# A change to a kernel

A Trainium2 kernel in raw Bass. Each change is traced through the code before it is run; then its result is given, and at the end why.

## The inputs

From the reference program:

~~~python
D_MODEL = 1024
BATCH = 1
SEQ = 256
DEPTH = 2
DEC_BATCH = 8
DEC_SEQ = 1
PAST_LEN = 2048
PAGE_SIZE = 128
S5_GROUP = 16
S5_STATE = 64
S5_WIDTH = D_MODEL
S5_GROUPS = S5_WIDTH // S5_GROUP
SSD_WIDTH = D_MODEL
SSD_HEAD_DIM = 64
SSD_HEADS = SSD_WIDTH // SSD_HEAD_DIM
SSD_GROUPS = 4
SSD_HEADS_PER_GROUP = SSD_HEADS // SSD_GROUPS
SSD_STATE = 128
SSD_CONV = 4
SSD_CONV_DIM = SSD_WIDTH + 2 * SSD_GROUPS * SSD_STATE
RET_HEADS = 4
RET_QK_DIM = 128
RET_V_DIM = 256
RET_QK_WIDTH = RET_HEADS * RET_QK_DIM
RET_WIDTH = RET_HEADS * RET_V_DIM
ROPE_BASE = 10000.0
N_BRANCH = 3
D_FF = 4 * D_MODEL
CHUNK = 128
EPS = 1e-6
IN_SIZES = (S5_WIDTH, SSD_WIDTH, SSD_CONV_DIM, SSD_HEADS, RET_QK_WIDTH, RET_QK_WIDTH, RET_WIDTH, RET_WIDTH, N_BRANCH * D_MODEL)
N_IN = sum(IN_SIZES)
kernel_name = "hybrid_s5_ssd_retention_gated_decoder_step"
F32 = jnp.float32
~~~

The reference program's inputs, by name, type and shape:

~~~text
x_prompt: float32 [1, 256, 1024]
x_sample: float32 [8, 1, 1024]
state_s5_re: float32 [2, 8, 64, 64]
state_s5_im: float32 [2, 8, 64, 64]
state_ssd: float32 [2, 8, 16, 64, 128]
state_conv: float32 [2, 8, 3, 2048]
state_ret: float32 [2, 8, 4, 256, 128]
norm1_w: float32 [2, 1024]
w_in: float32 [2, 1024, 10256]
s5_a_re: float32 [2, 64, 64]
s5_a_im: float32 [2, 64, 64]
s5_log_dt: float32 [2, 64]
s5_b_re: float32 [2, 64, 64, 16]
s5_b_im: float32 [2, 64, 64, 16]
s5_c_re: float32 [2, 64, 16, 64]
s5_c_im: float32 [2, 64, 16, 64]
s5_d: float32 [2, 1024]
w_s5_out: float32 [2, 1024, 2048]
ssd_conv_w: float32 [2, 4, 2048]
ssd_conv_b: float32 [2, 2048]
ssd_dt_bias: float32 [2, 16]
ssd_a_log: float32 [2, 16]
ssd_d: float32 [2, 16]
ssd_norm_w: float32 [2, 1024]
w_ssd_out: float32 [2, 1024, 1024]
w_ret_out: float32 [2, 1024, 1024]
w_out: float32 [2, 1024, 1024]
norm2_w: float32 [2, 1024]
w_mlp_up: float32 [2, 1024, 4096]
w_mlp_down: float32 [2, 4096, 1024]
final_norm_w: float32 [1024]
~~~

## The kernel

This version passes the check below. Parts that the changes do not touch are left out, as marked.

~~~python
import math
from contextlib import ExitStack
import numpy as np
import concourse.bass as bass
from concourse import mybir
F32 = mybir.dt.float32
ALU = mybir.AluOpType
ACT = mybir.ActivationFunctionType
P = 128
D_MODEL = 1024
SEQ = 256
DEPTH = 2
SAMPLES = 8
PAST_LEN = 2048
TOK = SEQ + SAMPLES
NB = D_MODEL // P
D_FF = 4096
S5_GROUPS, S5_STATE, S5_CH = 64, 64, 16
PAIRS = S5_GROUPS // 2
LIFT = 4
CHUNKS = SEQ // LIFT
HEADS, HEAD_DIM, SSD_G, SSD_N = 16, 64, 4, 128
CONV_DIM = 2048
CB = CONV_DIM // P
TAPS = 4
XC_W = TAPS - 1 + SEQ + SAMPLES * TAPS
# ... lines 27 to 46 left out
def constant_table():
# ... lines 48 to 64 left out
    for h, gamma in enumerate(retention_gammas()):
# ... lines 66 to 76 left out
O_PRM = O_CONST + CONST_W
# ... lines 78 to 85 left out
O_QK = O_G + NB * TOK
O_V = O_QK + NB * TOK
O_XC = O_V + NB * TOK
O_R = O_XC + CB * XC_W
SLOTS = 1 + CHUNKS + 2 * SAMPLES
U4_W = CHUNKS + 2 * SAMPLES
O_SV = O_R
O_U4 = O_SV + SLOTS * 64
O_GW = O_U4 + PAIRS * U4_W
O_BB = O_GW + 8192
O_CT = O_BB + 1024
O_SM = O_CT + 1024
# ... lines 98 to 109 left out
SB_W = max(O_SM + 2048, O_M + NB * TOK)
O_HID = O_Z
O_RAW = O_U4
UNITS = ["u", "x0", "x1", "qk", "v", "g", "z", "s5a", "s5b", "gate0", "reto", "gate2", "gate1", "ssdo", "wo",
# ... lines 114 to 152 left out
PER_LAYER = dict(dec_in0=64, dec_in1=64, dec_in2=64, dec_in3=64, dec_out0=64, dec_out1=64, dec_out2=64, dec_out3=64,
                 gates_m=24, ssd_yz=8, scan_step=96, pair_sums=8,
                 conv_y=16, conv_t=16, conv_silu=16, gelu_arg=8, gelu_tanh=8, rope_done=8, g_silu=8, z_silu=8, exp_ready=16, exp_masked=16, wide_zero=8,
                 outer_ready=16, advanced=16, rows_out=16, picked=2, rows_in=48, spread=16)
SEMS = """square_sum vec_in s5_in b_in c_in h0_in convst_in head_in dtw_in raw_ready squares xn_ready prm_ready
    s5a_cols trig_arg trig_ready pool_zero u4_ready bd_ready tails_out pairs_joined scan_done newst_ready
# ... lines 159 to 161 left out
CONV_TANH_AT = [
    {**{("x1", 5 + i): [2 * i, 2 * i + 1] for i in range(3)}, **{("qk", b): [6 + b] for b in range(8)},
     ("v", 0): [14], ("v", 1): [15]},
    {**{("x0", 2 + k): [k] for k in range(6)}, **{("x1", b): [6 + b] for b in range(8)}, ("qk", 0): [14], ("qk", 1): [15]},
]
JOIN_AFTER = [5, 13]
def build_trunk(nc, t):
    ctx = ExitStack()
    with ctx:
        arena = ctx.enter_context(nc.sbuf_tensor("arena", [P, SB_W], F32))
        small = ctx.enter_context(nc.sbuf_tensor("small", [P, 192], F32))
# ... lines 173 to 179 left out
        def view(off, *dims, p0=0, p1=P):
            n = int(np.prod(dims))
            ap = arena[p0:p1, off:off + n]
            names = "abcd"[:len(dims)]
            if len(dims) > 1:
                ap = ap.rearrange(f"p ({' '.join(names)}) -> p {' '.join(names)}",
                                  **{k: d for k, d in zip(names, dims)})
            return ap
# ... lines 188 to 208 left out
        qk = view(O_QK, NB, TOK)
        v = view(O_V, NB, TOK)
        hid = view(O_HID, 32, TOK)
        xc = view(O_XC, CB, XC_W)
        sv = view(O_SV, SLOTS, 64)
        u4 = view(O_U4, PAIRS, U4_W)
        gw = view(O_GW, 2, PAIRS, P)
        bb = view(O_BB, 2, PAIRS, 16)
        ct = view(O_CT, 2, PAIRS, 16)
# ... lines 218 to 259 left out
        pwr = view(O_SM, 5, 2, PAIRS)
        a4r, a4i = view(O_SM + 320, 64), view(O_SM + 384, 64)
        qfac = view(O_SM + 448, 2, PAIRS)
        trig = view(O_SM + 512, 8, 2, PAIRS)
        a8w = view(O_SM + 896, 2, 64)
        s5v = view(O_SM + 1024, 4, PAIRS)
        vrow = view(O_SM + 1152, P)
        prow = view(O_SM + 1280, 4, P, p1=PAIRS)
        dtrow = view(O_SM + 1792, 2, p1=PAIRS)
        a1r, a1i = small[:, 64:128], small[:, 128:192]
        et = view(O_SM + 1024, 4, 16, 16)
        news = view(O_STOUT, 4, P)
        newp = view(O_STOUT + 512, P, p1=64)
        braw = view(O_SV + 1024, 2, PAIRS, 16)
        btmp = view(O_SV + 2048, 4, PAIRS, 16)
# ... lines 275 to 282 left out
        tailc = view(O_G + 1900, CB, 11)
# ... lines 284 to 294 left out
        picked = [small[:, 0:64], view(O_PRM + PR_VS, 64)]
# ... lines 296 to 309 left out
        with nc.Block() as block:
            @block.sync
            def _(sp):
# ... lines 313 to 326 left out
                for lyr in range(DEPTH):
                    s = of_layer[lyr]
                    for name, arr, col in (("u", "w_in", COL_U), ("x0", "w_in", COL_X), ("x1", "w_in", COL_X + 1024),
                                           ("qk", "w_in", COL_QK), ("v", "w_in", COL_V), ("g", "w_in", COL_G),
# ... lines 331 to 372 left out
            def _(pe):
# ... lines 374 to 393 left out
                def prep(lyr):
# ... lines 395 to 413 left out
                    def c_and_states():
                        pe.wait_ge(s["c_in"], 64)
                        for ri, nm in enumerate(("cre", "cim")):
# ... lines 417 to 428 left out
                        for j in range(CB):
# ... lines 430 to 441 left out
                def mixer(lyr, with_prep):
# ... lines 443 to 503 left out
                    unit("qk", xn)
# ... lines 505 to 521 left out
                    def s5_outputs(hf):
                        if hf == 0:
                            pe.wait_ge(s["scan_done"], 2)
# ... lines 525 to 545 left out
                    def sample_rows():
                        pe.wait_ge(s["picked"], PER_LAYER["picked"] * (lyr + 1))
                        o = open_fill("rows")
                        pe.transpose(o[0:64, 0:P], picked[0], ident)
                        close_fill(pe.transpose(o[0:64, P:2 * P], picked[1], ident), "rows")
# ... lines 551 to 585 left out
                    def ret_scores(hh):
                        scores(f"rs{hh}", qk[:, 4 + hh, :], qk[:, hh, :])
# ... lines 588 to 599 left out
                    pe.wait_ge(s["rope_done"], PER_LAYER["rope_done"] * lyr + 8)
                    ret_scores(0)
                    ret_scores(1)
                    for tb in range(2):
                        o = open_fill(f"rk{tb}")
                        for hh in range(4):
                            mm = pe.transpose(o[:, hh * P:(hh + 1) * P], qk[:, 4 + hh, tb * P:(tb + 1) * P], ident)
# ... lines 607 to 634 left out
                    for i, r in enumerate((DT_AC, DT_DELTA, DT_DW)):
# ... lines 636 to 642 left out
                    for i in range(4):
                        o = open_fill(f"sv{i}")
                        for j in range(4):
                            tb = i // 2
                            mm = pe.transpose(o[:, j * P:(j + 1) * P], xc[:, 4 * (i % 2) + j, tb * P:(tb + 1) * P], ident)
                        close_fill(mm, f"sv{i}")
                    for tb in range(2):
                        o = open_fill(f"sb{tb}")
                        for gg in range(4):
                            mm = pe.transpose(o[:, gg * P:(gg + 1) * P], xc[:, 8 + gg, tb * P:(tb + 1) * P], ident)
# ... lines 653 to 662 left out
                    scores("ss0", xc[:, 8, :], xc[:, 12, :])
# ... lines 664 to 676 left out
                    def in_reto(m):
                        if m > 0:
                            head_outputs(m - 1)
                        if m % 2 and m < 7:
                            gg = (m + 1) // 2
                            scores(f"ss{gg}", xc[:, 8 + gg, :], xc[:, 12 + gg, :])
# ... lines 683 to 688 left out
                    unit("ssdo", xc[:, :, 0:TOK], ready="ssd_norm")
# ... lines 690 to 763 left out
            def _(act):
# ... lines 765 to 776 left out
                def prep(lyr):
# ... lines 778 to 797 left out
                    def load_states():
                        for ri, name in enumerate(("state_s5_re", "state_s5_im")):
# ... lines 800 to 804 left out
                    def load_rest():
                        act.dma_start(convst, vec("state_conv", lyr).rearrange("b t c -> (b t) c")).then_inc(s["convst_in"], 16)
                        for i, name in enumerate(("ssd_dt_bias", "ssd_a_log", "ssd_d")):
# ... lines 808 to 827 left out
                    def keep_c_and_states():
                        for ri, nm in enumerate(("cre", "cim")):
                            for i in range(2):
                                filled(act, f"{nm}{i}")
                                src = bank(f"{nm}{i}").rearrange("p (m g c) -> p m g c", g=2, c=16)
                                copy(ct[0:64, ri, 16 * i:16 * i + 16, :], src[0:64, :, 0, :])
                                is_drained(copy(ct[64:128, ri, 16 * i:16 * i + 16, :], src[64:128, :, 1, :]), f"{nm}{i}")
# ... lines 835 to 837 left out
                        is_drained(copy(xc[:, :, TAPS - 1 + SEQ:].rearrange("p k (b t) -> p k b t", t=TAPS)[:, :, :, 0:TAPS - 1],
                                        bank("cs")[:, 0:24 * CB].rearrange("p (k b t) -> p k b t", k=CB, t=TAPS - 1)), "cs")
# ... lines 840 to 845 left out
                def mixer(lyr, with_prep):
# ... lines 847 to 863 left out
                    def xbc(k, ps):
                        copy(xc[:, k, TAPS - 1:TAPS - 1 + SEQ], ps[:, 0:SEQ])
                        copy(xc[:, k, new0:XC_W:TAPS], ps[:, SEQ:TOK])
# ... lines 867 to 879 left out
                    def qk_block(b, ps):
                        copy(qk[:, b, :], ps)
                        copy(zr[0:64, b, :], ps[64:128, :])
                        return copy(zr[64:128, b, :], ps[0:64, :])
                    def in_qk(b):
                        conv_tanh("qk", b)
# ... lines 886 to 889 left out
                    drain_unit(lyr, "qk", qk_block, before=in_qk)
# ... lines 891 to 898 left out
                    def g_block(b, ps):
                        act.wait_ge(s["rope_done"], PER_LAYER["rope_done"] * lyr + b + 1)
                        copy(g[:, b, :], ps, 0.5)
                        return tanh(zr[:, b, :], ps)
                    def keep_toeplitz(hf):
                        filled(act, f"K{hf}")
                        for j in range(4):
                            src = bank(f"K{hf}")[32 * j:32 * j + 32, :].rearrange("p (i c) -> p i c", i=4)
                            for r in range(LIFT):
                                ins = copy(toep[32 * r:32 * r + 32, j:16:4, 32 * r:P], src[:, :, 0:P - 32 * r])
                        is_drained(ins, f"K{hf}")
                    def keep_outputs(hf):
# ... lines 911 to 914 left out
                        for mm in range(4):
                            rows = slice(32 * mm, 32 * mm + 32)
# ... lines 917 to 924 left out
                    def in_g(b):
                        if b == 0:
                            act.wait_ge(s["conv_silu"], PER_LAYER["conv_silu"] * lyr + 16)
# ... lines 928 to 975 left out
                    def store_s5_states():
                        drained(act, "nss")
                        drained(act, "nsp")
                        for ri, nm in enumerate(("re", "im")):
# ... lines 980 to 1080 left out
                    def in_gate1(b):
                        if b < 4:
                            for k in (2 * b, 2 * b + 1):
                                act.wait_ge(s["ssd_yz"], PER_LAYER["ssd_yz"] * lyr + k + 1)
                                nc.scalar.activation(sq8[:, k, :], xc[:, k, 0:TOK], ACT.Square).then_inc(s["ssdsq"], 1)
# ... lines 1086 to 1088 left out
                    drain_unit(lyr, "gate1", lambda b, ps: tanh(qk[:, b, :], ps), before=in_gate1)
# ... lines 1090 to 1190 left out
            def _(dve):
# ... lines 1192 to 1203 left out
                def prep(lyr, chain):
# ... lines 1205 to 1216 left out
                    def exponents():
                        dve.wait_ge(s["trig_ready"], 1)
                        dve.wait_ge(s["s5_in"], 48)
                        for i in range(2):
                            V.tensor_tensor(prow[:, 2 + i, :].rearrange("p (g n) -> p g n", g=2),
                                            prow[:, i, :].rearrange("p (g n) -> p g n", g=2),
                                            dtrow[:, :, None].to_broadcast([PAIRS, 2, 64]), ALU.mult).then_inc(s["s5a_cols"], 1)
# ... lines 1224 to 1226 left out
                    def angles():
# ... lines 1228 to 1230 left out
                        for i, turn in enumerate((0.0, 0.25)):
# ... lines 1232 to 1286 left out
                    def input_factors():
                        dve.wait_ge(s["b_in"], 32)
                        cmul(bb[:, 0, :, :], bb[:, 1, :, :], pairwise(qfac[:, 0, :], PAIRS), pairwise(qfac[:, 1, :], PAIRS),
# ... lines 1290 to 1319 left out
                def mixer(lyr, chain, first):
                    s = of_layer[lyr]
                    bank, filled, drained, is_drained = fills_of(lyr)
                    def inverse_root(name, src, dst):
                        drained(dve, name)
                        chain.link(V.reciprocal(dst, src))
# ... lines 1326 to 1347 left out
                    for mm in range(4):
                        src = u[32 * mm:32 * mm + 32, :, :]
                        for r in range(LIFT):
                            V.tensor_copy(u4[32 * r:32 * r + 32, mm:PAIRS:4, 8:72], src[:, :, r:SEQ:LIFT])
                        V.tensor_copy(u4[0:32, mm:PAIRS:4, 0:8], src[:, :, SEQ:TOK])
                        ins = V.tensor_copy(u4[96:128, mm:PAIRS:4, 72:80], src[:, :, SEQ:TOK])
                    ins.then_inc(s["u4_ready"], 1)
                    if first:
                        for sl in range(4):
                            for r in range(LIFT):
                                slice_part(sl, r)
                            keep_slice(sl)
                    drained(dve, "cs")
                    dve.wait_ge(s["prm_ready"], 1)
                    def conv_silu(k):
                        dve.wait_ge(s["conv_t"], PER_LAYER["conv_t"] * lyr + k + 1)
                        y, th = convy[:, k % 3, 0, :], convy[:, k % 3, 1, :]
                        V.scalar_tensor_tensor(xc[:, k, 0:SEQ], th[:, 0:SEQ], 1.0, y[:, 0:SEQ], ALU.add, ALU.mult)
                        new0 = TAPS - 1 + SEQ
                        V.scalar_tensor_tensor(xc[:, k, SEQ:TOK], th[:, new0:CONV_OUT:TAPS], 1.0, y[:, new0:CONV_OUT:TAPS],
                                               ALU.add, ALU.mult).then_inc(s["conv_silu"], 1)
                    def rotary(k):
                        unit_drained(dve, lyr, "qk", k + 1)
                        cs_, sn_ = (cosq, sinq) if k < 4 else (cosk, sink)
                        chain.step(V.tensor_tensor(qk[:, k, :], qk[:, k, :], cs_, ALU.mult))
                        chain.step(V.tensor_tensor(zr[:, k, :], zr[:, k, :], sn_, ALU.mult))
                        chain.wait()
                        V.tensor_tensor(qk[:, k, :], qk[:, k, :], zr[:, k, :], ALU.add).then_inc(s["rope_done"], 1)
                    halves = lambda lo: sv[:, lo:lo + CHUNKS, :].rearrange("p (j two) (i m) -> p j two i m", two=2, i=2)
                    wide = lambda ap: ap.rearrange("p (i m) -> p i m", i=2)[:, None, :, :]
                    def add_advanced(dst, src, tmp):
                        shape = [P, src.shape[1], 2, PAIRS]
                        chain.link(V.tensor_tensor(tmp, src, wide(a4r).to_broadcast(shape), ALU.mult))
                        chain.link(V.tensor_tensor(dst, dst, tmp, ALU.add))
                        chain.link(V.tensor_tensor(tmp[:, :, ::-1, :], src, wide(a4i).to_broadcast(shape), ALU.mult))
                        return V.tensor_tensor(dst, dst, tmp, ALU.add)
                    for k in range(CB):
                        y = convy[:, k % 3, 0, :]
                        w0 = PR_CW + k
                        unit_drained(dve, lyr, "x0" if k < NB else "x1", k % NB + 1)
                        chain.link(V.tensor_scalar(y, xc[:, k, 0:CONV_OUT], prm[:, w0:w0 + 1], prm[:, PR_CB + k:PR_CB + k + 1],
                                                   ALU.mult, ALU.add))
                        for tap in range(1, TAPS):
                            wt = w0 + CB * tap
                            ins = V.scalar_tensor_tensor(y, xc[:, k, tap:tap + CONV_OUT], prm[:, wt:wt + 1], y,
                                                         ALU.mult, ALU.add)
                            if tap < TAPS - 1:
                                chain.link(ins)
                        ins.then_inc(s["conv_y"], 1)
                        if k >= 1:
                            conv_silu(k - 1)
                        if k == JOIN_AFTER[lyr]:
                            for i in range(12, 16):
                                drained(dve, f"V{i}")
                            add_advanced(halves(9)[:, :, 1], halves(9)[:, :, 0], view(O_V, CHUNKS // 2, 2, PAIRS))\
                                .then_inc(s["pairs_joined"], 1)
                    conv_silu(CB - 1)
                    def output_matrices(hf):
                        lo, hi = 16 * hf, 16 * hf + 16
                        for tau in range(5):
                            pr, pi = pairwise(pwr[:, tau, 0, lo:hi], 16), pairwise(pwr[:, tau, 1, lo:hi], 16)
                            cr, ci = ct[:, 0, lo:hi, :], ct[:, 1, lo:hi, :]
                            chain.step(V.tensor_tensor(et[:, 0, :, :], cr, pr, ALU.mult))
                            chain.step(V.tensor_tensor(et[:, 1, :, :], ci, pi, ALU.mult))
                            chain.step(V.tensor_tensor(et[:, 2, :, :], cr, pi, ALU.mult))
                            chain.step(V.tensor_tensor(et[:, 3, :, :], ci, pr, ALU.mult))
                            chain.wait()
                            for g2 in range(2):
                                hv, cc = slice(64 * g2, 64 * g2 + 64), slice(16 * g2, 16 * g2 + 16)
                                chain.step(V.tensor_tensor(eb[hv, 0, :, tau, cc], et[hv, 0, :, :], et[hv, 1, :, :],
                                                           ALU.subtract))
                                chain.step(V.scalar_tensor_tensor(eb[hv, 1, :, tau, cc], et[hv, 2, :, :], -1.0,
                                                                  et[hv, 3, :, :], ALU.mult, ALU.subtract))
                            chain.wait()
                        for g2 in range(2):
                            hv, cc = slice(64 * g2, 64 * g2 + 64), slice(16 * g2, 16 * g2 + 16)
                            for ri in range(2):
                                ins = V.tensor_copy(bblk[hv, ri, :, cc], bb[hv, ri, lo:hi, :])
                                if g2 + ri < 2:
                                    chain.step(ins)
                        ins.then_inc(s["e_ready"], 1)
                    for nm in ("cre0", "cre1", "cim0", "cim1"):
                        drained(dve, nm)
# ... lines 1431 to 1448 stand in the diff
                            .then_inc(s["g_silu"], 1)
                    for k in range(4):
                        silu_g(k)
                    filled(dve, "Y03")
                    output_matrices(1)
                    for k in range(4, NB):
                        silu_g(k)
                    def advance(n, factor):
                        b, place, queries = n % 8, n % 4, 0 if n < 8 else 4
                        dve.wait_ge(s["outer_ready"], PER_LAYER["outer_ready"] * lyr + n + 1)
                        dve.wait_ge(s[f"dec_in{place}"], PER_LAYER["dec_in0"] * lyr + 16 * (n // 4 + 1))
                        for blk in range(NB):
                            st = dec[place][:, blk, :]
                            chain.step(V.scalar_tensor_tensor(st, st, factor(blk, b), outer[:, b % 2, blk, :],
                                                              ALU.mult, ALU.add))
                        chain.wait()
                        for blk in range(NB):
                            ins = V.tensor_tensor_reduce(outer[:, b % 2, blk, :], dec[place][:, blk, :],
                                                         spread_of(n)[:, queries + blk // 2, :], 1.0, 0.0, ALU.mult, ALU.add,
                                                         ys[:, blk, b:b + 1])
                        ins.then_inc(s["advanced"], 1)
                    def ret_gamma(blk, b):
                        return gam[blk // 2]
                    def gelu_argument(k):
                        drained(dve, f"Y{k // 4}{k % 4}")
                        chain.link(V.scalar_tensor_tensor(zr[:, k, :], u[:, k, :], prm[:, PR_D + k:PR_D + k + 1], zr[:, k, :],
                                                          ALU.mult, ALU.add))
                        chain.link(V.scalar_tensor_tensor(u[:, k, :], zr[:, k, :], 0.044715, zr[:, k, :], ALU.mult, ALU.mult))
                        V.scalar_tensor_tensor(u[:, k, :], u[:, k, :], 1.0, zr[:, k, :], ALU.add, ALU.mult)\
                            .then_inc(s["gelu_arg"], 1)
                    for k in range(NB):
                        gelu_argument(k)
                    filled(dve, "dt")
                    dve.wait_ge(s["head_in"], 48)
                    X, E_, S_, DL, LA, AC, DW, RH = (dts[:, i, :] for i in range(8))
                    chain.link(V.tensor_scalar(X, bank("dt")[0:HEADS, 0:TOK], c16[0:HEADS, 0:1], None, ALU.add))
                    for p0 in (32, 64):
                        chain.link(V.tensor_tensor(X, X, bank("dt")[p0:p0 + HEADS, 0:TOK], ALU.add))
                    is_drained(V.tensor_tensor(X, X, bank("dt")[96:96 + HEADS, 0:TOK], ALU.add), "dt")
                    drained(dve, "dt")
                    chain.link(V.tensor_scalar(S_, X, -1.0, None, ALU.mult))
                    V.tensor_tensor(E_, X, S_, ALU.max).then_inc(s["dt_abs"], 1)
                    def weigh_keys(tb):
                        filled(dve, f"rk{tb}")
                        is_drained(V.tensor_tensor(btok[:, tb, :].rearrange("p (a b) -> p a b", a=4),
                                                   bank(f"rk{tb}")[:, :].rearrange("p (a b) -> p a b", a=4),
                                                   wend[:, tb, :][:, :, None].to_broadcast([P, RET_H, P]), ALU.mult), f"rk{tb}")
                    for hh in range(4):
                        filled(dve, f"rs{hh}")
                        if hh >= 2:
                            filled(dve, f"ry{hh - 2}")
                        is_drained(V.tensor_tensor(sc[:, hh % 2, :], bank(f"rs{hh}")[:, 0:SCORE_W], decay[:, hh, :], ALU.mult),
                                   f"rs{hh}")
                        if hh == 1:
                            weigh_keys(0)
                            weigh_keys(1)
                    for k in range(NB):
                        dve.wait_ge(s["gelu_tanh"], PER_LAYER["gelu_tanh"] * lyr + k + 1)
                        V.scalar_tensor_tensor(u[:, k, :], u[:, k, :], 1.0, zr[:, k, :], ALU.add, ALU.mult)\
                            .then_inc(s["gelu_done"], 1)
                    dve.wait_ge(s["dt_exp"], 1)
                    chain.link(V.tensor_scalar(S_, E_, 2.0, None, ALU.add))
                    chain.link(V.reciprocal(DL, S_))
                    chain.link(V.tensor_tensor(S_, E_, DL, ALU.mult))
                    chain.link(V.tensor_tensor(E_, S_, S_, ALU.mult))
                    chain.link(V.tensor_scalar(DL, E_, 1.0 / 17.0, None, ALU.mult))
                    for n in (15, 13, 11, 9, 7, 5, 3):
                        chain.link(V.scalar_tensor_tensor(DL, DL, 1.0 / n, E_, ALU.add, ALU.mult))
                    chain.link(V.scalar_tensor_tensor(DL, DL, 1.0, S_, ALU.add, ALU.mult))
                    chain.link(V.tensor_scalar(E_, X, 0.0, None, ALU.max))
                    chain.link(V.scalar_tensor_tensor(DL, DL, 2.0, E_, ALU.mult, ALU.add))
                    dve.wait_ge(s["alog_exp"], 1)
                    chain.link(V.tensor_scalar(LA, DL, c16[0:HEADS, 3:4], -1.0, ALU.mult, ALU.mult))
                    V.tensor_tensor_scan(AC[:, 0:SEQ], ones[0:HEADS, 0:1].to_broadcast([HEADS, SEQ]), LA[:, 0:SEQ], 0.0,
                                         ALU.mult, ALU.add).then_inc(s["acum_ready"], 1)
                    V.tensor_copy(RH[:, 0:8], DL[:, SEQ:TOK]).then_inc(s["dt_rows"], 1)
                    V.tensor_copy(RH[:, 16:17], c16[0:HEADS, 2:3]).then_inc(s["dt_rows"], 1)
                    for k in range(NB):
                        unit_drained(dve, lyr, "z", k + 1)
                        V.scalar_tensor_tensor(zg[:, k, :], m_[:, k, :], 1.0, zg[:, k, :], ALU.add, ALU.mult)\
# ... lines 1529 to 1558 left out
                    chain.step(V.tensor_tensor(vs, xc[:, 0:NB, SEQ:TOK], per_block[:, :, 0:8], ALU.mult))
                    for i in range(4):
                        filled(dve, f"sv{i}")
                        tb, half = i // 2, i % 2
                        src = bank(f"sv{i}")[:, :].rearrange("p (a b) -> p a b", a=8)
# ... lines 1564 to 1568 left out
                        V.tensor_tensor(half_of(vtok), src, weight(1), ALU.mult)
                        is_drained(V.tensor_tensor(half_of(vw), src, weight(2), ALU.mult), f"sv{i}")
# ... lines 1571 to 1579 left out
                    def log_decays(m):
# ... lines 1581 to 1583 left out
                        for h2 in range(2):
                            hd = 2 * m + h2
                            src = bank(f"sa{m}")[:, h2 * SEQ:(h2 + 1) * SEQ]
                            V.tensor_scalar(seg[:, h2, 0:SEQ], src, cols[:, hd:hd + 1], 0.0, ALU.subtract, ALU.min)
                            ins = V.tensor_scalar(seg[:, h2, SEQ:SCORE_W], src[:, P:SEQ], cols[:, 16 + hd:17 + hd], 0.0,
# ... lines 1589 to 1594 left out
                    for m in range(8):
# ... lines 1596 to 1600 left out
                        is_drained(V.scalar_tensor_tensor(xc[:, m, 0:SEQ], xc[:, m, 0:SEQ], per_block[:, m, 16:17],
# ... lines 1602 to 1606 left out
                    chain.step(V.tensor_tensor(vs, xc[:, 0:NB, SEQ:TOK],
# ... lines 1608 to 1612 left out
                    chain.link(V.tensor_tensor(xc[:, 0:NB, SEQ:TOK], vs, ys, ALU.add))
                    for k in range(NB):
                        V.tensor_tensor(xc[:, k, 0:TOK], xc[:, k, 0:TOK], zg[:, k, :], ALU.mult).then_inc(s["ssd_yz"], 1)
# ... lines 1616 to 1619 left out
                    for gg in range(4):
                        inverse_root(f"sn{gg}", head_rms[:, gg, :], head_rms[:, gg, :])
                        for k in (2 * gg, 2 * gg + 1):
                            V.scalar_tensor_tensor(xc[:, k, 0:TOK], xc[:, k, 0:TOK], prm[:, PR_SN + k:PR_SN + k + 1],
                                                   head_rms[:, gg, :], ALU.mult, ALU.mult).then_inc(s["ssd_norm"], 1)
                    for k in range(NB):
                        unit_drained(dve, lyr, "ssdo", k + 1)
                        chain.link(V.scalar_tensor_tensor(u[:, k, :], qk[:, k, :], 1.0, u[:, k, :], ALU.add, ALU.mult))
# ... lines 1628 to 1713 left out
            def _(pool):
                G = nc.gpsimd
                chain = Chain(pool, pool_step)
                def layer(lyr):
# ... lines 1718 to 1724 left out
                    G.memset(xc[:, :, 0:TAPS - 1], 0.0).then_inc(s["pool_zero"], 1)
                    pool.wait_ge(s["pairs_joined"], 1)
                    both = trig.rearrange("p a b c -> p (a b c)")[:, 0:128].rearrange("p (w i m) -> p w i m", w=2, i=2)
                    for step in range(CHUNKS // 2):
                        if step > 0:
                            pool.wait_ge(s["scan_step"], PER_LAYER["scan_step"] * lyr + 3 * step)
                        now = sv[:, 8 + 2 * step:9 + 2 * step, :].to_broadcast([P, 2, 64])
                        new = sv[:, 10 + 2 * step:11 + 2 * step, :].rearrange("p o (i m) -> p (o i) m", i=2)
                        G.tensor_tensor(both.rearrange("p w i m -> p w (i m)"), a8w, now, ALU.mult)\
                            .then_inc(s["scan_step"], 1)
                        pool.wait_ge(s["scan_step"], PER_LAYER["scan_step"] * lyr + 3 * step + 1)
                        G.tensor_tensor(new, new, both[:, 0, :, :], ALU.add).then_inc(s["scan_step"], 1)
                        pool.wait_ge(s["scan_step"], PER_LAYER["scan_step"] * lyr + 3 * step + 2)
                        G.tensor_tensor(new, new, both[:, 1, ::-1, :], ALU.add).then_inc(s["scan_step"], 1)
                    pool.wait_ge(s["scan_step"], PER_LAYER["scan_step"] * lyr + 3 * CHUNKS // 2)
# ... lines 1740 to 1742 left out
                    fac = lambda ap: ap.rearrange("p (i m) -> p i m", i=2)[:, None, :, :].to_broadcast([P, SAMPLES, 2, PAIRS])
# ... lines 1744 to 1816 left out
~~~

## The check

Each version is built for the chip and then run in the instruction-level simulator with its race detector on. The run must end, and the outputs must be finite and agree with the reference within bounds. A version can fail by a data race, a semaphore race, a deadlock, NaN or inf, wrong values, a read of memory that it has not written, or a refusal by the build. The simulator fills memory that was never written with NaN and refuses most reads of bytes that still belong to an earlier tile.

## Change 1, to the kernel above

~~~diff
--- before.py
+++ after.py
@@ -1431,18 +1431,19 @@
                     dve.wait_ge(s["wide_zero"], PER_LAYER["wide_zero"] * (lyr + 1))
                     output_matrices(0)
                     dve.wait_ge(tables_in, 16)
+                    def fill_even_slots():
+                        fill_tmp = view(O_SM + 1024, CHUNKS // 4, 2, PAIRS)
+                        dve.wait_ge(s["scan_step"], PER_LAYER["scan_step"] * lyr + 3 * CHUNKS // 2)
+                        for part in range(2):
+                            js = slice(part * CHUNKS // 4, (part + 1) * CHUNKS // 4)
+                            add_advanced(halves(9)[:, js, 0], halves(8)[:, js, 0], fill_tmp).then_inc(s["scan_done"], 1)
+                            dve.wait_ge(s["scan_done"], part + 1)
+                    if lyr == 0:
+                        fill_even_slots()
                     for k in range(NB):
                         rotary(k)
-                    dve.wait_ge(s["rope_done"], PER_LAYER["rope_done"] * (lyr + 1))
-                    dve.wait_ge(s["conv_silu"], PER_LAYER["conv_silu"] * (lyr + 1))
-                    for i, src in enumerate((qk[:, :, SEQ:TOK], xc[:, 8:CB, SEQ:TOK])):
-                        V.tensor_copy(picked[i].rearrange("p (b k) -> p k b", k=NB), src).then_inc(s["picked"], 1)
-                    fill_tmp = view(O_SM + 1024, CHUNKS // 4, 2, PAIRS)
-                    dve.wait_ge(s["scan_step"], PER_LAYER["scan_step"] * lyr + 3 * CHUNKS // 2)
-                    for part in range(2):
-                        js = slice(part * CHUNKS // 4, (part + 1) * CHUNKS // 4)
-                        add_advanced(halves(9)[:, js, 0], halves(8)[:, js, 0], fill_tmp).then_inc(s["scan_done"], 1)
-                        dve.wait_ge(s["scan_done"], part + 1)
+                    if lyr > 0:
+                        fill_even_slots()
                     def silu_g(k):
                         unit_drained(dve, lyr, "g", k + 1)
                         V.scalar_tensor_tensor(g[:, k, :], zr[:, k, :], 1.0, g[:, k, :], ALU.add, ALU.mult)\
~~~

### Trace

1. The diff has one hunk, in the VectorE `mixer`, taken part by part.
 - (a) A local function `fill_even_slots` is added. It touches `fill_tmp` at `O_SM + 1024`, the `sv` slots through `halves`, `scan_step` (wait) and `scan_done` (increment and wait).
 - (b) In layer 0 it is called before the `rotary` loop.
 - (c) The waits on `rope_done` and `conv_silu` after the loop are removed.
 - (d) The loop of two `V.tensor_copy(picked[i]..., src).then_inc(s["picked"], 1)` is removed. It touched `picked[0]` = `small[:, 0:64]`, `picked[1]` = `view(O_PRM + PR_VS, 64)`, and the semaphore `picked`.
 - (e) The inline fill is removed, and in layer 1 the function is called where it stood.

2. Part (a), scan counts. The Pool loop runs `CHUNKS // 2` = 32 steps with three increments each. Step 0 goes to 1, 2, 3. Step 16 waits for 48 and goes to 51. Step 31 waits for 93 and ends at 96. The function waits for `96 * lyr + 3 * 64 // 2`, which is 96 in layer 0 and 192 in layer 1. The table holds `scan_step=96`. The sums agree and the expression is the removed one.

3. Part (a), slots and scratch. For `part` 0, `js` is 0:16, and for `part` 1 it is 16:32. `halves(9)[:, js, 0]` names slots 9, 11, ..., 39 and then 41, ..., 71. `halves(8)[:, js, 0]` names 8, 10, ..., 38 and then 40, ..., 70. Slot 8 is the initial state, and 10 to 70 are written by Pool as `10 + 2 * step`, the last read being step 30. The wait for 96 covers all of them. Slots 9 to 71 odd are other bytes than Pool's even slots, so the in-place update has no contending Pool write. `fill_tmp` holds 16 * 2 * 32 = 1024 columns, from `O_SM + 1024` to `O_SM + 2048`. `SB_W` reserves to `O_SM + 2048`, so it is in bounds.

4. Does `fill_tmp` overwrite live data when called right after `output_matrices(0)`? `et` is `view(O_SM + 1024, 4, 16, 16)`, 1024 columns, the same bytes. The last reads of `et` are the `eb` writes for `tau` = 4, followed by `chain.wait()`. The later `bblk` copies read `bb`, not `et`. The scratch is therefore free in layer 0. In layer 1 the `rotary` calls merely stand between them. `trig`, where Pool keeps `both`, ends at `O_SM + 1024` and does not overlap.

5. Part (b): can layer 0 stall because the fill precedes `rotary`? The scan needs `pairs_joined`, incremented by VectorE at `k == JOIN_AFTER[0]` = 5, long before. The printed scan loop waits only for itself. Some Pool lines before it (1718 to 1724) are left out. ScalarE's `g_block` waits for `rope_done`, and PE waits for it before `ret_scores(0)`; both are merely delayed. ScalarE's `in_qk` drain does not wait for `rope_done` in what is printed. No cycle through the scan is visible.

6. `scan_done` by hand: `part` 0 increments to 1 and waits for 1; `part` 1 increments to 2 and waits for 2. PE's `pe.wait_ge(s["scan_done"], 2)` is met as before. The call in layer 1 uses `part + 1` unchanged, and `scan_done` is not in `PER_LAYER`, so it keeps per-layer counts. The function is called exactly once in either layer, since `lyr == 0` and `lyr > 0` exclude each other.

7. Operand legality of the moved work: `add_advanced` takes the same access patterns as before, VectorE reading and writing SBUF in fp32. No operand is new. Its internal `chain.link` calls order each multiplication and addition against the next. The final addition is ordered by the wait on `scan_done`.

8. Part (c): do the two removed waits leave a later VectorE read of `xc` or `qk` unordered? ScalarE's `in_g(0)` has `act.wait_ge(s["conv_silu"], PER_LAYER["conv_silu"] * lyr + 16)`, and `silu_g` has VectorE wait with `unit_drained(dve, lyr, "g", k + 1)`. That carries the order of all 16 `conv_silu` writes back to VectorE before `vs` is computed from `xc`. For `qk`, `g_block` waits for `rope_done` up to `b + 1`, so the drain of the eighth `g` block carries the eight rotary results likewise. Later consumers have an order by another path.

9. Part (d): who now increments `picked`? The removed loop did `i` = 0 and `i` = 1, one increment each, making 2 per layer. The table has `picked=2`, so these two were the entire per-layer count. The added lines contain no `then_inc(s["picked"], ...)` and no write to `picked[0]` or `picked[1]`. No other printed line increments it.

10. Who waits for it? PE's `sample_rows` has `pe.wait_ge(s["picked"], PER_LAYER["picked"] * (lyr + 1))`. In layer 0 the threshold is 2 * 1 = 2. The value starts at 0 and remains 0. The following transposes of `picked[0]` and `picked[1]` into `"rows"` are never issued, nor is any later PE instruction, since PE takes its stream in order. The call site of `sample_rows` is left out, but the function exists to make the row data behind `rows_out` and `spread`.

11. Might the missing data show first as an unwritten read or as wrong values? The reader of the two buffers stands behind the very wait that cannot be met. So neither the transpose of `small[:, 0:64]` nor that of the `PR_VS` columns runs on stale bytes. Downstream, VectorE waits in `filled(...)` for fills that PE would make after this point, so the other engines stop one after another.

12. Weighing. The moved fill is consistent: its scan wait, scratch and slots close on the printed lines. The removed waits are covered through the `g` drain. The removed producer of `picked` is certain on every schedule: PE needs 2 in layer 0 and gets 0. No race is seen ahead of it. The forecast is that the run does not end, with PE standing in `sample_rows` of the first layer.

Verdict before the run: it deadlocks (chance of passing: 3 in 100).

### Result

The version deadlocked.

~~~text
DeadlockException: Deadlock detected!
simulate(): machine quiescent with 12 timeline(s) still parked — deadlock:
  Core 0: PE is stuck at I-1461 (EventSemaphore, just before kernel.py:549): picked (Sem156) is 0 and must be >= 2. Nothing found on this core adds to it.
  Core 0: DVE is stuck at I-8451 (TensorTensor, kernel.py:1501): bank_filled0 (Sem122) is 15 and must be >= 17. PE I-1468 (Matmult, kernel.py:579) would add 1, but comes 6 instructions after I-1461, where PE is stuck; 42 more instructions would add to it.
  Core 0: PL is stuck at I-11008 (PartitionBroadcast, kernel.py:1762): rows_in (Sem157) is 0 and must be >= 32. ACT I-6036 (DMACopy, kernel.py:947) would add 16, but comes 25 instructions after I-5992, where ACT is stuck; 5 more instructions would add to it.
  Core 0: SP is stuck at I-120 (DMACopy, kernel.py:317): proj_filled (Sem119) is 56 and must 
~~~

## Trying a fix

Steps 9 and 10 found it: PE at I-1461 needs `picked` (Sem156) at 2, it is 0, and nothing adds to it. A repair can restore both copies, with the `rope_done` and `conv_silu` waits for their sources, after `rotary`, before the layer 1 fill.

~~~diff
--- before.py
+++ after.py
@@ -1443,4 +1443,8 @@
                     for k in range(NB):
                         rotary(k)
+                    dve.wait_ge(s["rope_done"], PER_LAYER["rope_done"] * (lyr + 1))
+                    dve.wait_ge(s["conv_silu"], PER_LAYER["conv_silu"] * (lyr + 1))
+                    for i, src in enumerate((qk[:, :, SEQ:TOK], xc[:, 8:CB, SEQ:TOK])):
+                        V.tensor_copy(picked[i].rearrange("p (b k) -> p k b", k=NB), src).then_inc(s["picked"], 1)
                     if lyr > 0:
                         fill_even_slots()
~~~

The two copies bring `picked` to 2 in layer 0 and 4 in layer 1, and the waits for 8 and 16 per layer order their sources. Layer 1 regains its original order. The remaining risk is the early fill of layer 0, whose scratch or slots might meet a left-out user. The failed run had VectorE at line 1501, past that fill, without a reported race, so a pass is likely. Chance of passing: 93 in 100.

The patched version passed the check.

The run confirms that with both copies back the program ends with correct outputs and no race, with the layer 0 fill still ahead of `rotary`; the patched version was not run on a chip. The patch cures the fault and keeps the early fill. It gives up the removal of the two waits. Copies and waits came back together, so the run does not prove that each wait is needed.

## Why change 1 failed

A wait for a count that its semaphore has not reached never ends if nothing adds to the semaphore any more. The rule comes from code and message; a chip would hang there too (not run), and the Trainium skill's hang guide lists unsatisfiable waits as a cause. Before the change, the copy loop gave PE both the count and the bytes. The two waits ordered its reads after VectorE's own writes, since the skill's VectorE page says that DRAIN does not make a same-engine read after write safe.

The trace in hindsight. The forecast was right. Steps 9 and 10 decided it. Recounted: the scan ends at 96 and 192, the even slots that the fill reads end at 70, the odd ones that it updates at 71, and `fill_tmp` holds 16 * 2 * 32 = 1024 columns.

Step 9 could speak only of printed lines; the message settles that nothing on the core adds to `picked`. The call site of `sample_rows`, left out in step 10, is settled as reached by PE parked in it. Step 10's purpose for `sample_rows` was a guess. Step 5 rested partly on left-out Pool lines; the patched version, with the same moved fill, settles that the order does not stall.

To carry over. When a block is rewritten to move part of it, list every `then_inc` in the removed lines and match each to one in the added lines. For any left over, compare the remaining increments with the `wait_ge` thresholds on every engine.
